# A change to a kernel

A Trainium2 kernel in raw Bass. Each change is traced through the code before it is run; then its result is given, and at the end why.

## The inputs

From the reference program:

~~~python
D_MODEL = 1024
BATCH = 1
SEQ = 512
DEPTH = 2
CHUNK = 64
HEAD_DIM = 64
ROT_DIM = HEAD_DIM // 4
ROPE_THETA = 500000.0
N_HEADS_A = 6
N_HEADS_B = 5
N_HEADS_C = 5
WIDTH_A = N_HEADS_A * HEAD_DIM
WIDTH_B = N_HEADS_B * HEAD_DIM
WIDTH_C = N_HEADS_C * HEAD_DIM
MIX_WIDTH = WIDTH_A + WIDTH_B + WIDTH_C
IDX_HEADS = 8
IDX_DIM = 64
TOPK_MAX = 256
PREV_CHUNKS = 8
BAND = (PREV_CHUNKS + 1) * CHUNK
REL_CLIP = 128
Q_BLOCK = 128
N_BRANCH = 3
FFN_HIDDEN = -(-8 * D_MODEL // (3 * 256)) * 256
RMS_EPS = 1e-6
FORGET_BIAS_LO = 2.0
FORGET_BIAS_HI = 6.0
SPLIT_SIZES = (WIDTH_A, WIDTH_A, WIDTH_A, IDX_HEADS * IDX_DIM, IDX_DIM, IDX_HEADS,
               3 * WIDTH_B, 3 * WIDTH_C, N_HEADS_C, N_BRANCH * D_MODEL)
IN_WIDTH = sum(SPLIT_SIZES)
CTX_LEN = 256
GRID_W = 64
POOL_WIDTH = 512
POOL_WINDOWS = (2, 4, 8, 16)
POOL_GROUPS = len(POOL_WINDOWS)
POOL_GC = POOL_WIDTH // POOL_GROUPS
N_HEADS = 4
V_DIM = 2 * HEAD_DIM
QK_WIDTH = N_HEADS * 2 * HEAD_DIM
ROPE_BASE = 10000.0
def setup_inputs(seed=0):
    out = dict(first_inputs(seed))
    for name, value in second_inputs(seed + 1).items():
        if name != "x":
            out[name + "_2"] = value
    return out
def setup_inputs(seed=0):
    import zlib
    import numpy as np
    out = dict(_drawn_inputs(seed))
    spreads = {}
    factors = {'ada_b': 3.679,
     'norm1_g': 4.099,
     'rel_bias': 3.373,
     'g_mix_2': 7.047,
     'g_mlp_2': 3.836,
     'lam_q2_2': 5.216,
     'g_subln_2': 8.0}
    for name, (base, spread) in spreads.items():
        noise = np.random.default_rng([zlib.crc32(name.encode()), seed]).standard_normal(out[name].shape)
        drawn = base * np.exp(spread * noise) if base else spread * noise
        out[name] = __import__('jax').numpy.asarray(drawn.astype(out[name].dtype))
    for name, factor in factors.items():
        out[name] = (out[name] * factor).astype(out[name].dtype)
    return out
~~~

## The kernel

This version passes the check below. Parts that the changes do not touch are left out, as marked.

~~~python
from contextlib import ExitStack
import numpy as np
import concourse.bass as bass
from concourse import mybir
from concourse.alu_op_type import AluOpType as ALU
F32 = mybir.dt.float32
F32R = mybir.dt.float32r
BF16 = mybir.dt.bfloat16
I32 = mybir.dt.int32
ACT = mybir.ActivationFunctionType
AX = mybir.AxisListType
P = 128
D = 1024
KT = D // P
T = 512
TT = T // P
TC = 256
TA = TC + T
HD = 64
# ... lines 20 to 24 left out
HA, HB, HC, HI = 6, 5, 5, 8
WA, WB, WC = HA * HD, HB * HD, HC * HD
OQA, OKA, OVA = 0, WA, 2 * WA
OQI = 3 * WA
# ... lines 29 to 38 left out
TQI, TKI, NT = 9, 13, 29
FCOL, WICOL = HD, 96
# ... lines 41 to 46 left out
DEPTH = 2
PAD = 8
UPAD = TA + 4 * PAD
REL_ROW = 512
SLOT = KT * 2 * P
# ... lines 52 to 60 stand in the diff
class Signal:
    def __init__(self, nc, scope, name, counts, step=1):
        self.sem, self.step, self.value = scope.enter_context(nc.semaphore(name)), step, 0
        self.counts = counts.setdefault(name, {})
    def up(self, *key):
        self.value += self.step
        self.counts[key] = self.value
        return self.sem, self.step
    def note(self, *key):
        self.counts[key] = self.value
    def at(self, *key):
        return self.sem, self.counts.get(key, self.step)
class Map:
    def __init__(self, nc, at):
        self.nc, self.at = nc, at
    def take(self, name, shape, dt=F32):
        size = int(np.prod(shape[1:])) * (2 if dt == BF16 else 4)
        t = self.nc.alloc_sbuf_tensor_at(name, shape, dt, offset=self.at)
        self.at += -(-size // 32) * 32
        return t
# ... lines 81 to 101 left out
ADA = ada_groups()
ADA_BANKS = {"start": (0, 2), "norm1": (3, 6), "norm2": (3, 6), "in1": (3, 6), "in2": (3, 6), "rope": (6, 7), "A": (6, 7), "B": (6, 7), "feed": (6, 7),
             "gm": (6, 7), "up2": (6, 7)}
ROUND = 8
TILES2 = {0: (("q", 1), ("k", 1), ("u", 3), ("u", 2)), 1: (("q", 2), ("k", 2), ("v", 1), ("p", 3)),
          2: (("p", 2), ("q", 3), ("k", 3), ("u", 1)), 3: (("u", 0), ("end", 0))}
FILL = {"index": [("A", "q", c) for c in range(3)],
# ... lines 109 to 118 stand in the diff
OUT2_AT = {3: 4, 4: 5, 7: 3, 8: 2, 9: 6, 11: 1, 13: 0}
CENTRE_IN = {("q", 2): 3, ("v", 1): 2, ("u", 0): 1}
# ... lines 121 to 126 left out
def out2_banks(n, last):
    return [(3, 4, 0, 1)[n % 4]] if last else [(3, 4, 5, 0, 1, 2)[(2 * n + s) % 6] for s in range(2)]
# ... lines 129 to 135 stand in the diff
        yield *item, FILL_BANKS[stage][n % len(FILL_BANKS[stage])]
# ... lines 137 to 148 stand in the diff
        for _ in range(done, (i + 1) * total // slots):
            next(steps)
        done = (i + 1) * total // slots
        if i == slots - 1:
            for _ in steps:
                pass
        yield
# ... lines 156 to 165 left out
    def matrix(key, w, c0, cols, kt=KT, r0=0):
# ... lines 167 to 252 left out
def program(nc, counts, a):
    tensor, vector, scalar, gpsimd, sync = nc.tensor, nc.vector, nc.scalar, nc.gpsimd, nc.sync
    scope = ExitStack()
    def signal(name, step=1):
        return Signal(nc, scope, name, counts, step)
    top = Map(nc, SBUF0)
    X = top.take("x", [P, KT, TA])
# ... lines 260 to 263 left out
    ident, perm, meanm, dup, dupperm, sel = (cst[:, n, :] for n in range(6))
    eps = top.take("eps", [P, 1])
    cond = top.take("cond", [P, KT, 32 + 3 * ROUND - 3])
    mod = top.take("mod", [P, 48, 3])
    ada_bias = top.take("ada_bias", [P, 2 * DEPTH, 48])
# ... lines 269 to 277 left out
    one = Map(nc, top.at)
    identb = one.take("identity_bf16", [P, P], BF16)
    causal = one.take("causal_bf16", [P, P], BF16)
    hh = one.take("h_hi", [P, KT, T], F32R)
    hl = one.take("h_lo", [P, KT, T], F32R)
    ropec = one.take("rope_cos", [P, T])
# ... lines 284 to 292 stand in the diff
    cond_in = tmp1.take("cond_in", [P, 3, KT])
    cond_sigmoid = tmp1.take("cond_sigmoid", [P, 3, KT])
    pos = tmp1.take("pos_int", [P, T], I32)
# ... lines 296 to 298 left out
    oh = mix.take("o_hi", [P, 8, T], F32R)
    ol = mix.take("o_lo", [P, 8, T], F32R)
    q_b = Map(nc, mix.at - 10 * 4 * T).take("q_b", [P, 2, T])
    k_b = Map(nc, mix.at - 2 * 4 * T).take("k_b", [P, 2, T])
    att = Map(nc, mix.at)
    maska = att.take("select_mask", [P, TT, T], BF16)
# ... lines 305 to 314 stand in the diff
    work_out = Map(nc, gat.at).take("squares_out", [P, 3, T])
# ... lines 316 to 346 left out
    psum = scope.enter_context(nc.psum_tensor("psum", [P, 8 * 512], F32))
    bank = [psum[:, 512 * n:512 * n + 512] for n in range(8)]
    bt = pcol[:, 2 * KT:2 * KT + NT]
    bg = pcol[:, 2 * KT + NT:]
    heads_c = slice(FCOL, FCOL + HC)
    F, z = (frow[heads_c, n, :] for n in range(2))
# ... lines 353 to 355 left out
    for n, (key, kt, cols, pieces) in enumerate(order):
        slab[key] = (n % RAW, n_split % 2, kt, cols)
# ... lines 358 to 364 stand in the diff
    tile = signal("tile_done")
    ada_row, ada_col = signal("ada_row_done"), signal("ada_columns_done")
# ... lines 367 to 377 stand in the diff
    rope_a, rope_b, gated = signal("rope_product_a"), signal("rope_product_b"), signal("gated")
    def part_of(work, n, x0, x1):
        at = 0 if work.shape[-1] == TA else TC
        return work[:, n, x0 - at:x1 - at]
    def queries(kind, t):
        return q_b[:, t, :] if kind == "B" and t < 2 else qk[:, t, :]
    def keys(kind, t):
        return k_b[:, t, :] if kind == "B" and t < 2 else qk[:, 3 + t, :]
    def values_of(kind, c):
        if kind == "B" and c < 2:
            return X[:, :, c * P:c * P + P].rearrange("p (n a) d -> p n a d", a=2)[:, :, 0, :]
        return val[:, :, c * P:c * P + P]
# ... lines 390 to 400 left out
        for n, (key, kt, cols, pieces) in enumerate(order):
# ... lines 402 to 414 left out
    def gpsimd_engine():
        used = [None, None]
        for n, (key, kt, cols, pieces) in enumerate(order):
# ... lines 418 to 424 left out
            for half, (c0, c1) in enumerate(((0, kt // 2 * cols), (kt // 2 * cols, size))):
                gpsimd.tensor_scalar(whi[:, r, c0:c1], raw[:, raw_slot, c0:c1], 1.0, 1.0, ALU.mult,
                                     ALU.mult).then_inc(*split_hi.up(*key, half))
                gpsimd.wait_ge(*split_hi.at(*key, half))
                gpsimd.tensor_tensor(wlo[:, r, c0:c1], raw[:, raw_slot, c0:c1], whi[:, r, c0:c1].bitcast(F32),
                                     ALU.subtract).then_inc(*split.up(*key, half))
            split.note(*key)
# ... lines 432 to 438 stand in the diff
            if not rounds:
                return
            def columns(r):
                layer, j = rounds[r][-1]
                tensor.wait_ge(*ada_moved.at(layer, j))
# ... lines 444 to 489 left out
        def linear(key, w, c, h, cuts, banks, rows=None, k0=0):
# ... lines 491 to 610 left out
        def turn_values(l, kind, c, bk):
            tensor.wait_ge(*moved.at(l, kind, "v", c))
            for j in range(TT):
# ... lines 614 to 634 stand in the diff
            def swap_query(n, bk):
# ... lines 636 to 683 left out
        def top(l):
            steps = ada_steps("rope", l)
            turns = iter(ROPE_ORDER)
            for n, (kind, which, c, bk) in enumerate(fill_banks("top")):
                for k, _ in enumerate(tile1(l, kind, which, c, bk)):
                    if (kind, which, c) in (("B", "v", 1), ("B", "q", 0)) and k in (0, 3, 6):
                        t = next(turns)
                        swap(qk[:, t, :], T, 4 + t // 3, (l, "A", t), perm, moved.at(l, "A", "qk"[t // 3], t % 3))
# ... lines 692 to 765 stand in the diff
            for jj in range(KT // 2):
                for br in range(3 if jj else 0):
                    w = split_slab((l, "gate", jj, br))
                    for q in range(2):
                        bk = q
                        linear((l, "gate", jj, br, q), w, q * P, (hh, hl), [(0, T)], [bk])
                        free[bk] = moved.at(l, "gate", jj, br, q)
# ... lines 773 to 781 stand in the diff
                        tensor.wait_ge(*free[bk])
# ... lines 783 to 861 left out
            def turn(u, j0):
                n, t, nk, _ = units[u]
                q, j1 = u % 2, min(j0 + 4, nk // P)
                if j0 >= j1:
                    return
                tensor.wait_ge(*normed.at(L, "2", u))
                tensor.wait_ge(*free[6])
                for j in range(j0, j1):
                    ins = tensor.transpose(bank[6][:, (j - j0) * P:(j - j0) * P + P], prob2[:, q, j * P:j * P + P], ident)
                ins.then_inc(*turned.up(L, "2", u, j0))
                turned.note(L, "2", u)
                free[6] = probt_out.at(L, "2", u, j0)
# ... lines 874 to 890 left out
                tensor.wait_ge(*squared.at(L, "head", n))
# ... lines 892 to 1071 left out
        tensor.wait_ge(*dve_misc.at("cond"))
        start = ada_steps("start")
        for _ in range(ROUND - 1):
# ... lines 1075 to 1085 left out
        units = []
# ... lines 1087 to 1091 left out
    def scalar_engine():
        def layer_columns(l):
            scalar.dma_start(pcol[:], a["cols1"][l]).then_inc(*loaded["cols"].up(l))
        scalar.dma_start(cst[:], a["consts"]).then_inc(*loaded["const"].up())
# ... lines 1096 to 1102 stand in the diff
        scalar.dma_start(ada_bias[:], a["ada_b_cols"].rearrange("l p n -> p l n")).then_inc(*loaded["ada_bias"].up())
        layer_columns(0)
        scalar.dma_start(X[:, :, TC:TA], a["x_t"].rearrange("(k p) t -> p k t", p=P)).then_inc(*loaded["x"].up())
        def ada_steps(name, l=None):
            bk, cols = ADA_BANKS[name]
            for r, slots in enumerate(ada_rounds(ADA[name if l is None else (name, l)])):
                for _ in slots:
                    yield
                scalar.wait_ge(*ada_row.at("ada", *slots[-1]))
                scalar.copy(ada_rows[:, r % 2, :], bank[bk][:, 0:256]).then_inc(*ada_moved.up(*slots[-1]))
                for slot in slots:
                    ada_moved.note(*slot)
            yield
# ... lines 1116 to 1180 left out
        def move_tile1(l, kind, which, c, bk):
# ... lines 1182 to 1189 left out
            elif which == "k":
                t0 = TILE_OF[kind, "k"] + c
                scalar.activation(keys(kind, c), bank[bk][:, :], ACT.Identity,
                                  bias=bt[:, t0:t0 + 1]).then_inc(*moved.up(*key))
            else:
# ... lines 1195 to 1201 left out
                scalar.activation(staged(kind, c), bank[bk][:, :], ACT.Identity,
                                  bias=bt[:, t0:t0 + 1]).then_inc(*moved.up(*key))
                late.append((kind, c, bk))
        def move_values1(l, kind, c, bk):
            src = bank[bk][:, :].rearrange("p (n c) -> p n c", n=TT)
            scalar.wait_ge(*turned.at(l, kind, "v", c))
            scalar.copy(values_of(kind, c), src).then_inc(*moved.up(l, kind, "vt", c))
        def forget_log(l):
            scalar.wait_ge(*dve_misc.at(l, "absf"))
            scalar.activation(F, F, ACT.Exp, scale=-1.0).then_inc(*act_misc.up(l, "expf"))
            scalar.wait_ge(*act_misc.at(l, "expf"))
# ... lines 1213 to 1223 stand in the diff
        def top(l):
            steps = ada_steps("rope", l)
            fill = fill1(l, "top")
            for n in range(len(FILL["top"])):
                for k in range(KT):
                    next(fill)
# ... lines 1230 to 1319 stand in the diff
                        g = gate_place(jj, 2 * br + q)
                        if jj == 0:
                            scalar.wait_ge(*moved.at(l, "gate", 0, br, q))
                            scalar.activation(g, g, ACT.Sigmoid).then_inc(*moved.up(l, "sigmoid", 0, br, q))
# ... lines 1324 to 1326 left out
                        scalar.activation(g, halved(q), ACT.Sigmoid,
                                          bias=bg[:, br * KT + jj * 2 + q:br * KT + jj * 2 + q + 1]).then_inc(
# ... lines 1329 to 1470 left out
            def exponential(u):
                n, t, nk, _ = units[u]
                nm, rs = stat2[:, u % 4, 0:2], stat2[:, u % 4, 2:4]
                scalar.wait_ge(*maxed.at(L, "2", u))
                if u >= 2:
                    scalar.wait_ge(*turned.at(L, "2", u - 2))
                scalar.activation(prob2[:, u % 2, 0:nk], psum[:, 0:nk], ACT.Exp, bias=nm[:, 0:1], accum_out=rs[:, 0:1])
                if u:
                    scalar.wait_ge(*normed.at(L, "2", u - 1))
                at = max(nk, 512)
                scalar.activation(second2[:, 0:nk], psum[:, at:at + nk], ACT.Exp, bias=nm[:, 1:2],
                                  accum_out=rs[:, 1:2]).then_inc(*probs.up(L, "2", u))
            def take_out(u, j0):
                n, t, nk, _ = units[u]
                j1 = min(j0 + 4, nk // P)
                if j0 >= j1:
                    return
                scalar.wait_ge(*turned.at(L, "2", u, j0))
                if j0 == 0 and u:
                    scalar.wait_ge(*weighted.at(L, "2", u - 1))
                scalar.copy(probt2[:, j0 * P:j1 * P], bank[6][:, 0:(j1 - j0) * P]).then_inc(*probt_out.up(L, "2", u, j0))
                probt_out.note(L, "2", u)
            def out(u):
                n, t, nk, is_tok = units[u]
                if t == TA // P - 1 or (not is_tok and t == 1):
                    c0, c1 = TOK if is_tok else CTX
                    scalar.wait_ge(*weighted.at(L, "2", u))
                    scalar.copy(q_t[:, n, c0:c1], bank[7][:, 0:c1 - c0]).then_inc(*moved.up(L, "o2", n, is_tok))
                    if is_tok:
                        x0 = TC if last else 0
                        scalar.wait_ge(*moved.at(L, "o2", n, 1))
                        scalar.activation(k_t[:, n, x0:TA], q_t[:, n, x0:TA], ACT.Square).then_inc(*squared.up(L, "head", n))
                        ended.append(head_norm(n))
# ... lines 1504 to 1610 left out
    def vector_engine():
# ... lines 1612 to 1624 left out
        def ada_finish(name, l=None):
# ... lines 1626 to 1807 left out
        def select(l):
# ... lines 1809 to 1813 left out
            vector.memset(maska[:, 0, 0:P], 0.0).then_inc(*dve_misc.up(l, "mask"))
            vector.wait_ge(*dve_misc.at(l, "mask"))
# ... lines 1816 to 1828 stand in the diff
                                            op1=ALU.max).then_inc(*dve_misc.up(l, "absf"))
            elif part == "sum":
                vector.wait_ge(*act_misc.at(l, "lnf"))
                vector.scalar_tensor_tensor(out=z, in0=z, scalar=0.0, in1=F, op0=ALU.min,
# ... lines 1833 to 1857 stand in the diff
                                   relt[:, 383:384].to_broadcast((P, 256))).then_inc(*dve_misc.up(l, "diagonals", h))
                vector.wait_ge(*dve_misc.at(l, "diagonals", h))
# ... lines 1860 to 1912 stand in the diff
                    g = [gate_place(jj, 2 * br + q) for br in range(3)]
                    for br in range(3):
                        vector.wait_ge(*tile.at(l, "branch", jj, q, br))
                        vector.wait_ge(*moved.at(l, "sigmoid", jj, br, q))
# ... lines 1917 to 1919 left out
                    vector.tensor_tensor(x[0], x[0], g[1], ALU.add).then_inc(*gated.up(l, jj, q, "sum"))
# ... lines 1921 to 1927 left out
        def residual(key, l, part, segs, then=()):
# ... lines 1929 to 2129 left out
            def maximum(u):
                n, t, nk, _ = units[u]
                vector.wait_ge(*scored.at(L, "2", u))
                vector.tensor_reduce(
                    stat2[:, u % 4, 0:2],
                    psum[:, 0:2 * max(nk, 512)].rearrange("p (m k) -> p m k", m=2)[:, :, 0:nk],
                    AX.X, ALU.max, negate=True).then_inc(*maxed.up(L, "2", u))
# ... lines 2137 to 2259 left out
def constants():
    ident = np.eye(P, dtype=np.float32)
# ... lines 2262 to 2266 left out
        sel[32 * g + np.arange(3 * ROUND), np.arange(3 * ROUND)] = 1.0
    consts = np.stack([ident, swap, np.full((P, P), 1.0 / D, np.float32), dup, dup @ swap, sel], 1)
# ... lines 2269 to 2277 stand in the diff
    freq = 10000.0 ** (-j / (HD // 4.0))
    angle = np.concatenate([(t // 64)[:, None] * freq, (t % 64)[:, None] * freq], -1).T
    place = np.tile(HEAD2_ROWS, P // HD)
    angle = angle[place % (HD // 2)]
    half = np.where(place < HD // 2, -1.0, 1.0)[:, None]
# ... lines 2283 to 2286 left out
            edge[:, g, 8 + e] = w / min(w, (8 - e) + w // 2)
# ... lines 2288 to 2294 stand in the diff
    def heads(o, hs):
        return [c for h in hs for c in head(o, h)]
    zero = [-1]
    cols = list(range(3 * WA)) + heads(OQI, range(HI))
# ... lines 2299 to 2352 left out
~~~

## The check

Each version is built for the chip and then run in the instruction-level simulator with its race detector on. The run must end, and the outputs must be finite and agree with the reference within bounds. A version can fail by a data race, a semaphore race, a deadlock, NaN or inf, wrong values, a read of memory that it has not written, or a refusal by the build. The simulator fills memory that was never written with NaN and refuses most reads of bytes that still belong to an earlier tile. The race detector takes semaphore waits and drains, with what follows from them, as order. Queue order serves between TensorE's matmuls and transposes, except in the row-tile case below; on another engine it does not order a compute instruction's write after an earlier compute instruction's read, whatever the distance. It also counts as data races, when nothing orders them, two engines on one PSUM bank and 32-partition quadrant, reads included; two matmuls from different row tiles of one tiling mode into one bank and quadrant; and two Pool instructions in which different Q7 cores both read or both write the same 16 partitions, the cores being counted from each operand's start partition. A wait on an engine's compute instruction covers its earlier compute instructions. Most reads of SBUF or PSUM bytes last written under another tensor's name are refused, padding included.

## Change 1, to the kernel above

~~~diff
--- before.py
+++ after.py
@@ -52,9 +52,12 @@
 RAW = 3
 SBUF0 = 16512
 KINDS = "ABC"
-HEADS = {"A": HA, "B": HB, "C": HC}
-HEAD_ORDER = {"A": tuple(range(HA)), "B": tuple(range(HB)), "C": (4, 0, 1, 2, 3)}
-LAST_VALUES = {"A": ("A", 2), "B": ("B", 1), "C": ("C", 2)}
+PAIRS = {"A": (("A", 0), ("A", 1), ("A", 2)), "B": (("B", 0), ("B", 1)), "C": (("C", 2), ("C", 0), ("C", 1))}
+BIAS_PLACE = {("B", 0): 0, ("B", 1): 1, ("B", 2): 2, ("B", 3): 3, ("B", 4): 0, ("C", 4): 1, ("C", 0): 2, ("C", 1): 3,
+              ("C", 2): 0, ("C", 3): 1}
+DIAGONALS_AT = {("A", 0): 0, ("A", 3): 1, ("A", 5): 2, ("A", 7): 3, ("B", 5): 4}
+PREPARE_AT = {("A", 2): 0, ("A", 4): 1, ("A", 6): 2, ("A", 8): 3, ("B", 6): 4}
+FORGET_LOADS_AT = {("B", 7): (4,), ("C", 1): (0, 1), ("C", 5): (2, 3)}
 BRANCH = ((0, 1, 2), (3, 4, 5), (6, 7, 5))
 CHUNKS1 = ((0, 8), (8, 8), (16, 6))
 CTX, TOK = (0, TC), (TC, TA)
@@ -109,10 +112,10 @@
         "top": [("A", which, c) for which in "vk" for c in range(3)] + [("B", "v", 0), ("B", "v", 1), ("B", "q", 0)],
         "A": [("B", "q", 1), ("B", "k", 0), ("B", "k", 1)],
         "B": ([("C", "v", c) for c in range(3)] + [("C", "q", 2), ("C", "k", 2), ("C", "q", 0), ("C", "q", 1), ("C", "k", 0),
-                                                  ("C", "fcol", 0), ("C", "k", 1)]),
+                                                  ("C", "k", 1)]),
         "C": [("gate", "", g) for g in range(6)]}
 FILL_BANKS = {"index": (7, 5, 6), "top": (0, 1, 2, 3), "A": (4, 5), "B": (4, 5), "C": (4, 5)}
-FORGET_AT = {("v", 2): "absolute", ("q", 2): "log", ("k", 2): "sum", ("k", 1): "columns"}
+FORGET_AT = {("v", 2): "absolute", ("q", 2): "log", ("k", 2): "sum", ("q", 0): "store"}
 ROPE_ORDER = (0, 3, 1, 4, 2, 5)
 STEPS2 = {"q": KT, "k": KT + 4, "u": KT, "p": 1, "v": 3 * KT, "end": 16}
 SPLIT2_AT = {0: 4, 1: 5, 2: 3, 3: 2, 6: 6, 7: 1, 10: 0}
@@ -129,7 +132,7 @@
 def steps2(head, last):
     return sum(STEPS2[kind] + (0 if last or kind not in "qu" else 4) for kind, m in TILES2[head])
 def fill_steps(stage):
-    return sum(1 if which == "fcol" else KT for _, which, _ in FILL[stage])
+    return KT * len(FILL[stage])
 def fill_banks(stage):
     n = 0
     for item in FILL[stage]:
@@ -137,12 +140,14 @@
         n += 1
 def fill_key(l, kind, which, c):
     return (l, "gate", 0, c // 2, c % 2) if kind == "gate" else (l, kind, which, c)
-def half_of(kind, h):
-    return 1 if (kind, h) == ("C", 4) else h % 2
-def out_tile(kind, h):
-    return 5 if h == 4 and kind != "A" else {"A": 0, "B": 3, "C": 6}[kind] + h // 2
-def tile_kind(kind, t):
-    return "C" if (kind, t) == ("B", 2) else kind
+def heads_of(kind, t):
+    return (("B", 4), ("C", 4)) if (kind, t) == ("C", 2) else ((kind, 2 * t), (kind, 2 * t + 1))
+def out_tile(kind, t):
+    return 5 if (kind, t) == ("C", 2) else {"A": 0, "B": 3, "C": 6}[kind] + t
+def pair_units(stage):
+    return [(p, *pair, i) for p, pair in enumerate(PAIRS[stage]) for i in range(TT)]
+def trickles(stage, s):
+    return s % 3 > 0 if stage == "A" else s > 0
 def pace(steps, total, slots):
     done = 0
     for i in range(slots):
@@ -284,9 +289,7 @@
     ropes = one.take("rope_sin", [P, T])
     pcol = one.take("layer_columns", [P, 2 * KT + NT + 3 * KT])
     wicol = one.take("index_weights", [P, TT, HI])
-    stat = one.take("softmax_stats", [P, 4, 4])
-    negsel = one.take("minus_row_select", [P, HC, P])
-    fcol = one.take("forget_columns", [P, TT, HC])
+    stat = one.take("softmax_stats", [P, 4, 8])
     bq = one.take("scaled_query_bias", [P, 3, 3])
     tmp1 = Map(nc, one.at)
     cm = tmp1.take("causal_f32", [P, P])
@@ -305,10 +308,11 @@
     staging_c = Map(nc, mix.at).take("staging_c", [P, 2, T])
     qk = att.take("qk", [P, 6, T])
     val = att.take("values", [P, TT, WA])
-    soft = att.take("softmax_buffers", [P, 8, T])
+    soft = att.take("softmax_buffers", [P, 10, T])
     relt = att.take("bias_diagonals", [P, 384])
     frow = att.take("forget", [P, 2, T])
-    alone, prob, probt, biast = (soft[:, n:n + 2, :] for n in (0, 2, 4, 6))
+    prob, probt, biast = soft[:, 0:4, :], soft[:, 4:6, :], soft[:, 6:10, :]
+    forget_rows = nc.dram_tensor("forget_rows", (DEPTH, HC, T), F32, kind="Internal").ap()
     gat = Map(nc, mix.at)
     yh = gat.take("y_hi", [P, KT, T], F32R)
     yl = gat.take("y_lo", [P, KT, T], F32R)
@@ -358,7 +362,7 @@
         n_split += key[0] != "ada"
     arrived = [signal(f"weights_arrived{r}", 16) for r in range(RAW)]
     loaded = {n: signal(f"loaded_{n}", 16) for n in
-              ("cond", "const", "causal", "ada_bias", "pos", "rope", "x", "ctx", "negsel", "cols", "diagonals", "g1",
+              ("cond", "const", "causal", "ada_bias", "pos", "rope", "x", "ctx", "forget_store", "forget_rows", "cols", "diagonals", "g1",
                "axial", "cols2", "pool", "g2")}
     stored = signal("stored", 16)
     split_hi, split = signal("weights_rounded"), signal("weights_split")
@@ -367,11 +371,11 @@
     meaned, swapped, scored, turned = (signal(n) for n in ("squares_summed", "swapped", "scored", "turned"))
     weighted, aside = signal("values_weighted"), signal("aside_done")
     moved, squared, rooted, h_hi = (signal(n) for n in ("moved_out", "squared", "rooted", "h_rounded"))
-    ada_moved, probs, probt_out, biased = (signal(n) for n in ("ada_row_out", "probabilities", "prob_t_out", "bias_made"))
+    ada_moved, probs, probt_out = (signal(n) for n in ("ada_row_out", "probabilities", "prob_t_out"))
     o_hi, hid_hi, act_misc = signal("o_rounded"), signal("hidden_rounded"), signal("act_aside")
     paired, inverted, scaled, h_lo = (signal(n) for n in ("squares_paired", "inverted", "scaled", "h_split"))
     mod_done, roped, indexed, found = (signal(n) for n in ("mod_done", "roped", "indexed", "found"))
-    padded, zeroed = signal("query_alone"), signal("other_half_zeroed")
+    zeroed = signal("other_half_zeroed")
     masked, maxed, normed, o_lo = (signal(n) for n in ("masked", "maxed", "normed", "o_split"))
     hid_lo, summed, dve_misc = signal("hidden_split"), signal("residual_added"), signal("dve_aside")
     spread = signal("root_spread")
@@ -432,7 +436,6 @@
     def tensor_engine():
         free = [dve_misc.at("init")] * 8
         tensor.wait_ge(*loaded["const"].at())
-        tensor.wait_ge(*loaded["negsel"].at())
         def ada_steps(name, l=None):
             rounds = ada_rounds(ADA[name if l is None else (name, l)])
             bk, cols = ADA_BANKS[name]
@@ -614,21 +617,9 @@
                 ins = tensor.transpose(bank[bk][:, j * P:j * P + P], staged(kind, c)[:, j * P:j * P + P], ident)
             ins.then_inc(*turned.up(l, kind, "v", c))
             free[bk] = moved.at(l, kind, "vt", c)
-        def forget_columns(l, bk):
-            tensor.wait_ge(*dve_misc.at(l, "F"))
-            tensor.wait_ge(*free[bk])
-            for j in range(TT):
-                ins = tensor.matmul(bank[bk][:, j * HC:j * HC + HC], F[:, j * P:j * P + P], ident[heads_c, heads_c],
-                                    start=j == 0, stop=j == TT - 1, skip_group_check=True)
-            ins.then_inc(*aside.up(l, "fcol"))
-            free[bk] = dve_misc.at(l, "fcol")
         def fill1(l, stage):
             for kind, which, c, bk in fill_banks(stage):
-                if which == "fcol":
-                    forget_columns(l, bk)
-                    yield
-                else:
-                    yield from tile1(l, kind, which, c, bk)
+                yield from tile1(l, kind, which, c, bk)
         def index(l):
             qi = [val[:].rearrange("p n c -> p (n c)")[:, T * n:T * n + T] for n in range(3)] + [frow[:, 0, :]]
             ki, ki_alone = soft[:, 5, :], soft[:, 6:8, :]
@@ -692,74 +683,68 @@
                 if n >= 2:
                     next(steps, None)
             finish(steps)
-        def attend(l, kind):
-            heads = HEADS[kind]
-            units = [(h, i) for h in HEAD_ORDER[kind] for i in range(TT)]
+        def attend(l, stage):
+            units = pair_units(stage)
             def scores(u):
-                h, i = units[u]
-                w, bk = (i + 1) * P, u % 2
+                _, kind, t, i = units[u]
+                w = (i + 1) * P
                 if i == 0:
-                    tensor.wait_ge(*padded.at(l, kind, h))
-                    tensor.wait_ge(*(roped.at(l, "A", 3 + h // 2) if kind == "A" else
-                                     moved.at(l, tile_kind(kind, h // 2), "k", h // 2)))
-                    if kind == "C":
-                        row_bank = 6 + u // TT % 2
-                        tensor.wait_ge(*free[row_bank])
-                        tensor.matmul(bank[row_bank][:, :], negsel[heads_c, h, :], F, start=True,
-                                      stop=True).then_inc(*aside.up(l, "nf", h))
-                        free[row_bank] = biased.at(l, u + TT - 1)
-                tensor.wait_ge(*free[bk])
-                q_ = alone[:, half_of(kind, h), i * P:i * P + P]
-                k_ = keys(kind, h // 2)[:, 0:w]
-                if kind == "A":
-                    if u == 0:
-                        tensor.wait_ge(*masked.at(l))
-                    tensor.matmul(bank[bk][:, 0:w], identb[:], maska[:, i, 0:w], start=True, stop=False)
-                    ins = tensor.matmul(bank[bk][:, 0:w], q_, k_, start=False, stop=True)
-                elif kind == "B":
-                    ins = tensor.matmul(bank[bk][:, 0:w], q_, k_, start=True, stop=True)
-                else:
-                    tensor.matmul(bank[bk][:, 0:w], q_, k_, start=True, stop=False, skip_group_check=True)
-                    ins = tensor.matmul(bank[bk][:, w - P:w], identb[:], causal[:], start=False, stop=True,
-                                        skip_group_check=True)
-                ins.then_inc(*scored.up(l, kind, u))
-                free[bk] = probs.at(l, kind, u)
-            def turn(u):
-                i, q = units[u][1], u % 2
-                tensor.wait_ge(*normed.at(l, kind, u))
+                    for which, at in (("q", t), ("k", 3 + t)):
+                        tensor.wait_ge(*(roped.at(l, "A", at) if kind == "A" else moved.at(l, kind, which, t)))
+                tensor.wait_ge(*free[0])
+                tensor.wait_ge(*free[1])
+                heads = heads_of(kind, t)
+                for m, (head_kind, _) in enumerate(heads):
+                    rows = slice(HD * m, HD * m + HD)
+                    ins = tensor.matmul(bank[m][:, 0:w], queries(kind, t)[rows, i * P:i * P + P], keys(kind, t)[rows, 0:w],
+                                        start=True, stop=head_kind == "B", skip_group_check=True)
+                if u == 0 and stage == "A":
+                    tensor.wait_ge(*masked.at(l))
+                for m, (head_kind, _) in enumerate(heads):
+                    if head_kind == "A":
+                        ins = tensor.matmul(bank[m][:, 0:w], identb[:], maska[:, i, 0:w], start=False, stop=True,
+                                            skip_group_check=True)
+                    elif head_kind == "C":
+                        ins = tensor.matmul(bank[m][:, w - P:w], identb[:], causal[:], start=False, stop=True,
+                                            skip_group_check=True)
+                ins.then_inc(*scored.up(l, stage, u))
+                free[0] = free[1] = probs.at(l, stage, u, 1)
+            def turn(u, m):
+                i, q = units[u][3], 2 * (u % 2) + m
+                tensor.wait_ge(*normed.at(l, stage, u, m))
                 tensor.wait_ge(*free[2])
                 for j in range(i + 1):
                     ins = tensor.transpose(bank[2][:, j * P:j * P + P], prob[:, q, j * P:j * P + P], ident)
-                ins.then_inc(*turned.up(l, kind, u))
-                free[2] = probt_out.at(l, kind, u)
+                ins.then_inc(*turned.up(l, stage, u, m))
+                free[2] = probt_out.at(l, stage, u, m)
             def values(u):
-                (h, i), q = units[u], u % 2
-                tensor.wait_ge(*probt_out.at(l, kind, u))
+                p, kind, t, i = units[u]
+                for m in range(2):
+                    tensor.wait_ge(*probt_out.at(l, stage, u, m))
                 if i == 0:
                     tensor.wait_ge(*free[3])
-                    if (kind, h) == ("B", 4):
-                        tensor.wait_ge(*moved.at(l, "C", "vt", 2))
+                    tensor.wait_ge(*moved.at(l, kind, "vt", t))
                 for j in range(i + 1):
-                    ins = tensor.matmul(bank[3][:, i * P:i * P + P], values_of(kind, h // 2)[:, j, :],
-                                        probt[:, q, j * P:j * P + P], start=j == 0, stop=j == i)
-                ins.then_inc(*weighted.up(l, kind, u))
+                    for m in range(2):
+                        rows = slice(HD * m, HD * m + HD)
+                        ins = tensor.matmul(bank[3][rows, i * P:i * P + P], values_of(kind, t)[:, j, rows],
+                                            probt[:, m, j * P:j * P + P], start=j == 0, stop=j == i)
+                ins.then_inc(*weighted.up(l, stage, u))
                 if i == TT - 1:
-                    free[3] = o_lo.at(l, kind, h)
-            steps = ada_steps(kind, l) if kind != "C" else iter(())
-            fill = pace(fill1(l, kind), fill_steps(kind), len(units) + 2)
-            scores(0)
-            for u in range(len(units) + 2):
-                if u == 2:
-                    values_kind, c = LAST_VALUES[kind]
-                    tensor.wait_ge(*moved.at(l, values_kind, "vt", c))
-                if u + 1 < len(units):
-                    scores(u + 1)
-                next(fill)
-                if 1 <= u <= len(units):
-                    turn(u - 1)
-                if u >= 2:
-                    values(u - 2)
-                if u % 5 in (1, 3):
+                    free[3] = o_lo.at(l, stage, p)
+            steps = ada_steps(stage, l) if stage != "C" else iter(())
+            fill = pace(fill1(l, stage), fill_steps(stage), 3 * len(units))
+            for s in range(len(units) + 1):
+                if s < len(units):
+                    scores(s)
+                for part in range(3):
+                    next(fill, None)
+                    if s:
+                        if part < 2:
+                            turn(s - 1, part)
+                        else:
+                            values(s - 1)
+                if trickles(stage, s):
                     next(steps, None)
             finish(steps)
         def branches(l):
@@ -773,9 +758,9 @@
                     tile.note("slab", l, "gate", jj, br)
                 for br in range(3):
                     if jj == 0:
-                        tensor.wait_ge(*o_lo.at(l, KINDS[br], HEAD_ORDER[KINDS[br]][-1]))
+                        tensor.wait_ge(*o_lo.at(l, KINDS[br], len(PAIRS[KINDS[br]]) - 1))
                         if br == 1:
-                            tensor.wait_ge(*o_lo.at(l, "C", 4))
+                            tensor.wait_ge(*o_lo.at(l, "C", 0))
                     hi, lo = split_slab((l, "branch", jj, br))
                     for q in range(2):
                         bk = 2 + 3 * q + br
@@ -1096,7 +1081,6 @@
         for m, name in enumerate(("c_cols", "c2_cols", "cctx_cols")):
             scalar.dma_start(cond_in[:, m, :], a[name]).then_inc(*loaded["cond"].up())
         scalar.dma_start(cm[:], a["causal"]).then_inc(*loaded["causal"].up())
-        scalar.dma_start(negsel[heads_c], a["negsel"]).then_inc(*loaded["negsel"].up())
         scalar.dma_start(pos[:], a["positions"].to_broadcast((P, T))).then_inc(*loaded["pos"].up())
         scalar.wait_ge(*dve_misc.at("init"))
         scalar.dma_start(small[:, 0, 0:2], a["rope_cols"]).then_inc(*loaded["rope"].up())
@@ -1213,11 +1197,14 @@
             scalar.activation(F, F, ACT.Ln, bias=1.0).then_inc(*act_misc.up(l, "lnf"))
         def fill1(l, stage):
             for kind, which, c, bk in fill_banks(stage):
-                for k in range(1 if which == "fcol" else KT):
+                for k in range(KT):
                     if k == 3 and late:
                         move_values1(l, *late.pop())
                     if k == 4 and kind == "C" and FORGET_AT.get((which, c)) == "log":
                         forget_log(l)
+                    if k == 4 and kind == "C" and FORGET_AT.get((which, c)) == "store":
+                        scalar.wait_ge(*dve_misc.at(l, "F"))
+                        scalar.dma_start(forget_rows[l], F).then_inc(*loaded["forget_store"].up(l))
                     if k == KT - 1:
                         move_tile1(l, kind, which, c, bk)
                     yield
@@ -1230,90 +1217,61 @@
                 if n >= 2:
                     next(steps, None)
             finish(steps)
-        def attend(l, kind):
-            heads = HEADS[kind]
-            units = [(h, i) for h in HEAD_ORDER[kind] for i in range(TT)]
-            def bias(u):
-                (h, i), q = units[u], u % 2
-                w = (i + 1) * P
-                if i == 0:
-                    scalar.wait_ge(*aside.at(l, "nf", h))
-                    if u == 0:
-                        scalar.wait_ge(*dve_misc.at(l, "fcol"))
-                        scalar.wait_ge(*maxed.at(l, "B", HB * TT - 1))
+        def attend(l, stage):
+            units = pair_units(stage)
+            def exponential(u, m):
+                _, kind, t, i = units[u]
+                w, q = (i + 1) * P, 2 * (u % 2) + m
+                scalar.wait_ge(*maxed.at(l, stage, u, m))
                 if u >= 2:
-                    scalar.wait_ge(*maxed.at(l, kind, u - 2))
-                scalar.activation(biast[:, q, 0:w], bank[6 + u // TT % 2][:, 0:w], ACT.Identity,
-                                  bias=fcol[:, i, h:h + 1]).then_inc(*biased.up(l, u))
-            def exponential(u):
-                w, q, bk = (units[u][1] + 1) * P, u % 2, u % 2
-                nm, rs = stat[:, u % 4, 0:1], stat[:, u % 4, 1:2]
-                src, scale = bank[bk][:, 0:w], 1.0 if kind == "A" else -1.0
-                scalar.wait_ge(*maxed.at(l, kind, u))
-                if u >= 2:
-                    scalar.wait_ge(*turned.at(l, kind, u - 2))
-                scalar.activation(prob[:, q, 0:w], src, ACT.Exp, bias=nm, scale=scale,
-                                  accum_out=rs).then_inc(*probs.up(l, kind, u))
-            def take_out(u):
-                w, q = (units[u][1] + 1) * P, u % 2
-                scalar.wait_ge(*turned.at(l, kind, u))
-                if u >= 2:
-                    scalar.wait_ge(*weighted.at(l, kind, u - 2))
-                scalar.copy(probt[:, q, 0:w], bank[2][:, 0:w]).then_inc(*probt_out.up(l, kind, u))
+                    scalar.wait_ge(*turned.at(l, stage, u - 2, m))
+                scalar.activation(prob[:, q, 0:w], bank[m][:, 0:w], ACT.Exp, bias=stat[:, u % 4, m:m + 1],
+                                  scale=1.0 if kind == "A" else -1.0,
+                                  accum_out=stat[:, u % 4, 2 + m:3 + m]).then_inc(*probs.up(l, stage, u, m))
+            def take_out(u, m):
+                w = (units[u][3] + 1) * P
+                scalar.wait_ge(*turned.at(l, stage, u, m))
+                if u:
+                    scalar.wait_ge(*weighted.at(l, stage, u - 1))
+                scalar.copy(probt[:, m, 0:w], bank[2][:, 0:w]).then_inc(*probt_out.up(l, stage, u, m))
             def out(u):
-                h, i = units[u]
+                p, kind, t, i = units[u]
                 if i == TT - 1:
-                    p0, t = HD * half_of(kind, h), out_tile(kind, h)
-                    scalar.wait_ge(*weighted.at(l, kind, u))
-                    scalar.copy(oh[p0:p0 + HD, t, :], bank[3][p0:p0 + HD, :]).then_inc(*o_hi.up(l, kind, h))
-            def pad(n):
-                h = HEAD_ORDER[kind][n]
-                half = half_of(kind, h)
-                p0 = HD * half
-                if kind == "A":
-                    scalar.wait_ge(*zeroed.at(l))
-                    scalar.wait_ge(*roped.at(l, "A", h // 2))
-                else:
-                    scalar.wait_ge(*moved.at(l, tile_kind(kind, h // 2), "q", h // 2))
-                if n >= 2:
-                    scalar.wait_ge(*scored.at(l, kind, TT * (n - 2) + TT - 1))
-                elif kind != "A":
-                    before = KINDS[KINDS.index(kind) - 1]
-                    scalar.wait_ge(*scored.at(l, before, HEADS[before] * TT - 1))
-                scalar.copy(alone[p0:p0 + HD, half, :],
-                            queries(kind, h // 2)[p0:p0 + HD, :]).then_inc(*padded.up(l, kind, h))
-            steps = ada_steps(kind, l) if kind != "C" else iter(())
-            fill = pace(fill1(l, kind), fill_steps(kind), len(units) + 2)
-            pad(0)
-            if kind == "A":
-                diagonals(l, 0)
-            if kind == "C":
-                bias(0)
-            for u in range(len(units) + 2):
-                if u + 1 < len(units):
-                    if kind == "B" and units[u + 1][1] == 1 and units[u + 1][0] + 1 < heads:
-                        diagonals(l, units[u + 1][0] + 1)
-                    if kind == "C":
-                        bias(u + 1)
-                if u < len(units):
-                    exponential(u)
-                    if u % TT == 1 and u // TT + 1 < heads:
-                        pad(u // TT + 1)
-                next(fill)
-                if 1 <= u <= len(units):
-                    take_out(u - 1)
-                if u >= 2:
-                    out(u - 2)
-                if u % 5 in (1, 3):
+                    scalar.wait_ge(*weighted.at(l, stage, u))
+                    scalar.copy(oh[:, out_tile(kind, t), :], bank[3][:, :]).then_inc(*o_hi.up(l, stage, p))
+            steps = ada_steps(stage, l) if stage != "C" else iter(())
+            fill = pace(fill1(l, stage), fill_steps(stage), 3 * len(units))
+            for s in range(len(units) + 1):
+                if (stage, s) in DIAGONALS_AT:
+                    diagonals(l, DIAGONALS_AT[stage, s])
+                for part in range(3):
+                    next(fill, None)
+                    if s:
+                        if part < 2:
+                            take_out(s - 1, part)
+                        else:
+                            out(s - 1)
+                    if s < len(units) and part < 2:
+                        exponential(s, part)
+                for h in FORGET_LOADS_AT.get((stage, s), ()):
+                    forget_load(l, h)
+                if trickles(stage, s):
                     next(steps, None)
             finish(steps)
+        def forget_load(l, h):
+            place = BIAS_PLACE["C", h]
+            scalar.wait_ge(*loaded["forget_store"].at(l))
+            scalar.wait_ge(*(maxed.at(l, "C", TT - 1, 1) if h in (2, 3) else
+                             maxed.at(l, "B", TT - 1, 1) if h == 4 else maxed.at(l, "B", 2 * TT - 1, 1)))
+            scalar.dma_start(biast[:, place, :],
+                             forget_rows[l, h:h + 1, :].to_broadcast((P, T))).then_inc(*loaded["forget_rows"].up(l, h))
         def diagonals(l, h):
             if h:
                 scalar.wait_ge(*dve_misc.at(l, "diagonals", h - 1))
             src = bass.AP(a["rel"].tensor, l * (HB * REL_ROW) + h * REL_ROW, [[1, P], [1, 384]])
             scalar.dma_start(relt[:], src).then_inc(*loaded["diagonals"].up(l, h))
         def branches(l):
-            scalar.wait_ge(*weighted.at(l, "C", HC * TT - 1))
+            scalar.wait_ge(*weighted.at(l, "C", len(PAIRS["C"]) * TT - 1))
             for jj in range(KT // 2):
                 for br in range(3):
                     for q in range(2):
@@ -1816,13 +1774,10 @@
             vector.memset(maska[0:CHUNK, 0, CHUNK:P], NEG).then_inc(*masked.up(l))
         def top(l):
             select(l)
-            vector.wait_ge(*masked.at(l))
-            vector.memset(alone[HD:P, 0, :], 0.0)
-            vector.memset(alone[0:HD, 1, :], 0.0).then_inc(*zeroed.up(l))
             for t in ROPE_ORDER:
                 rope(qk[:, t, :], 4 + t // 3, (l, "A", t), moved.at(l, "A", "qk"[t // 3], t % 3))
             ada_finish("rope", l)
-        def forget(l, part, bk):
+        def forget(l, part):
             if part == "absolute":
                 vector.wait_ge(*moved.at(l, "f"))
                 vector.scalar_tensor_tensor(out=F, in0=z, scalar=-1.0, in1=z, op0=ALU.mult,
@@ -1833,25 +1788,17 @@
                                             op1=ALU.subtract).then_inc(*dve_misc.up(l, "logf"))
                 vector.wait_ge(*dve_misc.at(l, "logf"))
                 vector.tensor_tensor_scan(F, small[heads_c, 8, 0:1].to_broadcast((HC, T)), z, 0.0, ALU.mult,
-                                          ALU.add).then_inc(*dve_misc.up(l, "F"))
-            elif part == "columns":
-                vector.wait_ge(*aside.at(l, "fcol"))
-                vector.tensor_copy(fcol[:].rearrange("p n h -> p (n h)"),
-                                   bank[bk][:, 0:TT * HC]).then_inc(*dve_misc.up(l, "fcol"))
+                                          ALU.subtract).then_inc(*dve_misc.up(l, "F"))
         def fill1(l, stage):
-            column_bank = None
             for kind, which, c, bk in fill_banks(stage):
-                if which == "fcol":
-                    column_bank = bk
-                for k in range(1 if which == "fcol" else KT):
+                for k in range(KT):
                     if k == 4 and kind == "C" and (which, c) in FORGET_AT:
-                        forget(l, FORGET_AT[which, c], column_bank)
+                        forget(l, FORGET_AT[which, c])
                     yield
-        def attend(l, kind):
-            heads = HEADS[kind]
-            units = [(h, i) for h in HEAD_ORDER[kind] for i in range(TT)]
+        def attend(l, stage):
+            units = pair_units(stage)
             def prepare(h):
-                bias = biast[:, h % 2, :]
+                bias = biast[:, BIAS_PLACE["B", h], :]
                 vector.wait_ge(*loaded["diagonals"].at(l, h))
                 vector.tensor_copy(bias[:, 256:512], relt[:, 256:0:-1])
                 vector.tensor_copy(bias[:, 0:256],
@@ -1860,53 +1807,55 @@
                 vector.memset(bias[0:CHUNK, 448:512], NEG).then_inc(*dve_misc.up(l, "band", h))
                 vector.wait_ge(*dve_misc.at(l, "band", h))
             def maximum(u):
-                h, i = units[u]
-                w, q, bk = (i + 1) * P, u % 2, u % 2
-                nm = stat[:, u % 4, 0:1]
-                vector.wait_ge(*scored.at(l, kind, u))
+                _, kind, t, i = units[u]
+                w, nm = (i + 1) * P, stat[:, u % 4, 0:2]
+                vector.wait_ge(*scored.at(l, stage, u))
                 if kind == "A":
-                    ins = vector.tensor_reduce(nm, bank[bk][:, 0:w], AX.X, ALU.max, negate=True)
-                else:
-                    if kind == "B":
-                        extra = biast[:, h % 2, T - w:T]
-                    else:
-                        extra = biast[:, q, 0:w]
-                        vector.wait_ge(*biased.at(l, u))
-                    ins = vector.tensor_tensor_reduce(out=bank[bk][:, 0:w], in0=bank[bk][:, 0:w], in1=extra, scale=-1.0,
-                                                      scalar=3e38, op0=ALU.add, op1=ALU.min, accum_out=nm)
-                ins.then_inc(*maxed.up(l, kind, u))
+                    vector.tensor_reduce(nm, psum[:, 0:1024].rearrange("p (m k) -> p m k", m=2)[:, :, 0:w], AX.X, ALU.max,
+                                         negate=True).then_inc(*maxed.up(l, stage, u, 0))
+                    maxed.note(l, stage, u, 1)
+                    return
+                for m, head in enumerate(heads_of(kind, t)):
+                    bias = biast[:, BIAS_PLACE[head], :]
+                    if head[0] == "C" and i == 0 and (head[1] == 4 or m == 0):
+                        vector.wait_ge(*loaded["forget_rows"].at(l, 4 if head[1] == 4 else head[1] + 1))
+                    vector.tensor_tensor_reduce(out=bank[m][:, 0:w], in0=bank[m][:, 0:w],
+                                                in1=bias[:, T - w:T] if head[0] == "B" else bias[:, 0:w], scale=-1.0,
+                                                scalar=3e38, op0=ALU.add, op1=ALU.min,
+                                                accum_out=nm[:, m:m + 1]).then_inc(*maxed.up(l, stage, u, m))
             def normalise(u):
-                w, q = (units[u][1] + 1) * P, u % 2
-                rs, rr = stat[:, u % 4, 1:2], stat[:, u % 4, 2:3]
-                vector.wait_ge(*probs.at(l, kind, u))
-                vector.reciprocal(rr, rs).then_inc(*inverted.up(l, kind, u))
-                vector.wait_ge(*inverted.at(l, kind, u))
-                vector.tensor_scalar(prob[:, q, 0:w], prob[:, q, 0:w], rr, None,
-                                     ALU.mult).then_inc(*normed.up(l, kind, u))
+                w, q = (units[u][3] + 1) * P, 2 * (u % 2)
+                rs, rr = stat[:, u % 4, 2:4], stat[:, u % 4, 4:6]
+                for m in range(2):
+                    vector.wait_ge(*probs.at(l, stage, u, m))
+                vector.reciprocal(rr, rs).then_inc(*inverted.up(l, stage, u))
+                vector.wait_ge(*inverted.at(l, stage, u))
+                for m in range(2):
+                    vector.tensor_scalar(prob[:, q + m, 0:w], prob[:, q + m, 0:w], rr[:, m:m + 1], None,
+                                         ALU.mult).then_inc(*normed.up(l, stage, u, m))
             def out(u):
-                h, i = units[u]
+                p, kind, t, i = units[u]
                 if i == TT - 1:
-                    p0, t = HD * half_of(kind, h), out_tile(kind, h)
-                    vector.wait_ge(*o_hi.at(l, kind, h))
-                    vector.tensor_tensor(ol[p0:p0 + HD, t, :], bank[3][p0:p0 + HD, :], oh[p0:p0 + HD, t, :].bitcast(F32),
-                                         ALU.subtract).then_inc(*o_lo.up(l, kind, h))
-            fill = pace(fill1(l, kind), fill_steps(kind), len(units) + 2)
-            if kind == "B":
-                prepare(0)
-            for u in range(len(units) + 2):
-                if u + 1 < len(units) and kind == "B" and units[u + 1][1] == 0:
-                    prepare(units[u + 1][0])
-                if u < len(units):
-                    maximum(u)
-                next(fill)
-                if 1 <= u <= len(units):
-                    normalise(u - 1)
-                if u >= 2:
-                    out(u - 2)
-            if kind != "C":
-                ada_finish(kind, l)
+                    t = out_tile(kind, t)
+                    vector.wait_ge(*o_hi.at(l, stage, p))
+                    vector.tensor_tensor(ol[:, t, :], bank[3][:, :], oh[:, t, :].bitcast(F32),
+                                         ALU.subtract).then_inc(*o_lo.up(l, stage, p))
+            fill = pace(fill1(l, stage), fill_steps(stage), 3 * len(units))
+            for s in range(len(units) + 1):
+                if s < len(units):
+                    maximum(s)
+                for part in range(3):
+                    next(fill, None)
+                    if part == 1 and s < len(units):
+                        normalise(s)
+                if (stage, s) in PREPARE_AT:
+                    prepare(PREPARE_AT[stage, s])
+                if s:
+                    out(s - 1)
+            if stage != "C":
+                ada_finish(stage, l)
         def branches(l):
-            vector.wait_ge(*weighted.at(l, "C", HC * TT - 1))
+            vector.wait_ge(*weighted.at(l, "C", len(PAIRS["C"]) * TT - 1))
             for jj in range(KT // 2):
                 for q in range(2):
                     x = [halved(2 + 3 * q + br) for br in range(3)]
@@ -2269,9 +2218,6 @@
     d = np.arange(P) % HD
     inv = np.where(d < 16, 500000.0 ** (-(d % 8) / 8.0), 0.0)
     sign = np.where(d < 8, -1.0, np.where(d < 16, 1.0, 0.0))
-    negsel = np.zeros((HC, HC, P), np.float32)
-    for h in range(HC):
-        negsel[h, h] = -1.0
     causal = np.where(np.arange(P)[None, :] <= np.arange(P)[:, None], 0.0, NEG)
     t = np.arange(T)
     j = np.arange(HD // 4)
@@ -2288,7 +2234,7 @@
     second = {"cos2": np.cos(angle).astype(np.float32), "sin2": (np.sin(angle) * half).astype(np.float32),
               "edge": edge}
     return {**second, "consts": np.ascontiguousarray(consts), "rope_cols": np.stack([inv, sign], 1).astype(np.float32),
-            "negsel": negsel, "causal": causal.astype(np.float32)}
+            "causal": causal.astype(np.float32)}
 def packed_columns():
     def head(o, h):
         return list(range(o + h * HD, o + h * HD + HD))
~~~

### Trace

**Step 1. Hunks.**
- Constants: pairs of heads replace single heads. `BIAS_PLACE` maps heads onto four bias slots, and the schedule tables are new.
- `FILL["B"]` loses `fcol`, and `FORGET_AT` gains "store".
- Helpers: `heads_of`, `out_tile`, `pair_units` and `trickles` are new or rewritten.
- SBUF: `negsel` and `fcol` go, `stat` widens to 8, and `soft` goes from 8 to 10 rows. `prob` gets 4 rows, `probt` 2 and `biast` 4. `forget_rows` is a new DRAM tensor.
- Signals: `biased`, `padded` and `negsel` go. `forget_store` and `forget_rows` come.
- Tensor `attend`: 64-row score matmuls into banks 0 and 1, transposes into bank 2, half-column value matmuls into bank 3.
- Scalar: two exponentials per unit, the forget store and loads, no pads.
- Vector: no zeroing of `alone`, a subtracting scan, early `prepare`, paired maxima.
- `branches`: waits keyed by pair. The host constant `negsel` goes.

**Step 2. Space.** Before `mix`, 2560 + 96 bytes go and 64 come, which is 2592 fewer. `att` gains 4096. Its end therefore moves by about +1504 bytes. The lines that bound the total are left out, so no sum can be formed. `frow` and `relt` move up by 4096 inside `att`.

Could a fixed-address gate buffer now lie under `frow` in stage C? `gate_place` is left out. By stage C, F has been stored and the scalar queue has waited on `forget_store`, while `relt` is dead after `prepare(4)`. Nothing printed shows a conflict.

**Step 3. Score matmuls.** For m=0, rows 0:64 write bank 0. For m=1, rows 64:128 write bank 1. The two row tiles never share a bank. The mask matmuls then use all 128 rows, which is another tiling mode. `start=True` on the first clears the bank over all four quadrants (M=128), and the mask adds with `start=False`.

In stage B the increment sits on the m=1 matmul. Does it cover m=0? The Trainium skill's TensorE page has matmuls completing in program order, and a wait covers earlier instructions. `free[0] = free[1] = probs.at(..., 1)` covers exponential 0 as well, since it is earlier on the same engine.

**Step 4. Value matmuls.** `bank[3][rows, ...]` with 64 output columns at partition 0 or 64 makes column tiles. For i=3 the order is j=0 m=0 start, j=0 m=1 start, j=1 m=0, and so on. Would the second start wipe the first sum? The PSUM page confines the clear to the written quadrants: m=1 clears quadrants 2 and 3 only, m=0 quadrants 0 and 1. Earlier i columns lose bits but keep data. Each pair begins after `free[3]`, the `o_lo` of the previous pair, which follows `o_hi`.

**Step 5. Rotation of `prob`, `probt`, `stat`.** Unit 0 uses `prob` 0 and 1, unit 1 uses 2 and 3, and unit 2 uses 0 and 1 after `turned.at(u-2, m)`. `probt` m is rewritten after `weighted.at(u-1)`. At u=0 of stage B that wait is absent, but `out(11)` of stage A waited on `weighted(11)` (i=3).

For `stat`, rr of unit 4 overwrites that of unit 0. Same-queue order is not enough on Vector. However `scored(4)` comes from Tensor after it waited on `normed(0,1)`, so the earlier read is ordered. Stage lengths 12, 8 and 12 keep reuse at least four units apart across stages.

**Step 6. Step order, looking for a cycle.** At s=1 Tensor runs scores(1) after probs(0,1), turn(0,0) after normed(0,0), turn(0,1) after probt_out(0,0), then values(0). Scalar runs take_out(0,0), exponential(1,0), take_out(0,1), exponential(1,1). Vector runs maximum(1), then normalise(1). Each wait is on an earlier step or an earlier part. At s=12 only take-out, values and out remain.

Fills: A has 24 steps over 36 slots, B 72 over 24, C 48 over 36. All three engines pace equally, and slot 24 of B drains the rest. `next(fill, None)` tolerates the extra calls.

**Step 7. Forget chain.** In B, "absolute" is step 20 (slot 6), "log" step 28 (slot 9), "sum" step 36 (slot 12, s=4) and "store" step 44 (slot 14, s=4). Each waits on the one before. Load 4 at (B,7) waits on the store. On Vector "store" matches no branch of `forget`, so it does nothing.

Sign: the scan gives 1·state − z, the negated cumulative log. The old bias was F_i − F_j. F_i is constant along a row, and the maximum is taken with the bias in, so softmax cancels it. Magnitudes suit fp32.

**Step 8. Bias slots.**
- `prepare(4)` at (B,6) overwrites slot 0, last read as B0 at unit 3. Vector has waited on `probs(3, ...)`, and Scalar on `maxed(3, ...)`, which orders that read.
- Load C4 goes into slot 1 after `maxed(B,3,1)`.
- Loads 0 and 1 go into slots 2 and 3 after `maxed(B,7,1)`.
- Loads 2 and 3 go into slots 0 and 1 after `maxed(C,3,1)`.

All four match the last readers.

**Step 9. Shared DMA semaphore.** `forget_rows` counts 16 (h=4), 32, 48, 64, 80. Vector waits for 16 at C unit 0. Can load 0 help meet it? That load is issued at scalar step 1 after exponential(1,0), which needs `maxed(C,1)`, later than that wait. The wait for 48 needs both loads in flight in full. Loads 2 and 3 come at scalar s=5 after `maxed(5)`, past the unit-4 wait. Unit 8 waits for 80. No foreign increment can satisfy any of them.

**Step 10. Early diagonals.** `diagonals(0)` at (A,0) lost the `roped` wait in front of it. Vector scratch of the index stage is not fully printed. Scalar's last top move follows Tensor's later swaps, and these reuse banks 4 and 5 after earlier rope products, so Vector appears past `select`. At (A,3), h=1 waits for `prepare(0)` at vector step 2; (A,5), (A,7) and (B,5) follow likewise.

`prepare(0)` overwrites `soft` row 6, the index keys. `scored(A,0)` already orders Tensor's reads of it.

**Step 11. Overlays and outputs.** `q_b` lies on `oh` tiles 6 and 7, `k_b` on `ol` tiles 6 and 7. A and B write tiles 0 to 4. Pair (C,2) writes 5, and (C,0) writes 6 only after B has ended. Half 0 of tile 5 is B4 and half 1 is C4, as before. `branches` waits for the last pair of each kind and, for tile 5, for `o_lo(C,0)`.

**Step 12. Slab order.** `trickles` changes when ada slabs are consumed: eight trickles in A, eight in B. The list `order` is left out, so whether three raw slots still suffice cannot be shown; `finish` drains the remainder on both engines.

**Step 13. Weighing.** No printed line gives a fault. The riskiest new access is the DMA of forget rows into `biast`, closed by the `maxed` waits in `forget_load` and Vector's wait on `loaded["forget_rows"]`. What remains is the unseen slab order, the space total and the gate placement. The forecast is a pass.

Verdict before the run: it passes the check (chance of passing: 77 in 100).

### Result

The version passed the check. It also gave the right result on a Trainium2 chip.

## Why change 1 passed

A near version failed with a semaphore race:

~~~text
SemaphoreRace: DVE (I-25285) waits for semaphore $112 loaded_forget_rows >= 32, which can be met by Activation (I-21812) (incremented it to 32) and also by Activation (I-21815) (incremented it to 48): on hardware the wait may pass after either.
~~~

From that version to this one:

~~~diff
--- before.py
+++ after.py
@@ -1818,6 +1818,6 @@
                 for m, head in enumerate(heads_of(kind, t)):
                     bias = biast[:, BIAS_PLACE[head], :]
-                    if head[0] == "C" and i == 0:
-                        vector.wait_ge(*loaded["forget_rows"].at(l, head[1]))
+                    if head[0] == "C" and i == 0 and (head[1] == 4 or m == 0):
+                        vector.wait_ge(*loaded["forget_rows"].at(l, 4 if head[1] == 4 else head[1] + 1))
                     vector.tensor_tensor_reduce(out=bank[m][:, 0:w], in0=bank[m][:, 0:w],
                                                 in1=bias[:, T - w:T] if head[0] == "B" else bias[:, 0:w], scale=-1.0,
~~~

The riskiest spot is the one semaphore `loaded_forget_rows` shared by five DMAs per layer. In the first layer `forget_load` counts 16 for h=4, then 32, 48, 64 and 80 for h=0 to 3. `FORGET_LOADS_AT` issues 0 and 1 back to back at `("C", 1)`, and 2 and 3 at `("C", 5)`, with no wait on completion between them.

The near version waited `.at(l, head[1])`: 32 for head 0. The message says exactly this: `>= 32` can be met by I-21812 or by I-21815, which by the counts 32 and 48 are the loads of heads 0 and 1. Increments from both loads can fill the count before load 0 has fully landed. The Trainium skill's DMA page warns of it: with two DMAs in flight on one semaphore, partial completions of the later fill the earlier one's count.

Here `head[1] + 1` under `m == 0` waits for 48 at unit 4 and 80 at unit 8, the total of everything in flight. Head 4 waits for 16 alone. Loads 0 and 1 are issued after `exponential(1, 0)`, which needs `maxed` of unit 1, past that wait; loads 2 and 3 likewise follow the wait for 48. The deciding rule comes from the skill page and the message.

The trace in hindsight. The forecast was right. Step 9 decided it: it ran the counts 16 to 80, placed each load against Vector's waits, and noted that the wait for 48 needs both loads in full. Two sentences of step 6 are inexact. `take_out(s - 1, 0)` waits on `turn(s - 1, 0)` of the same step and part, so not every wait is on an earlier one; there is still no cycle, because that turn waits only on work that does not need this take-out. At s=12 the transposes of `turn(11, m)` also remain. Step 10's claim that Vector "appears past `select`" is inference over left-out lines, and steps 2 and 12 rested on unseen `gate_place`, space and `order` lines. The pass settles the space total and the slab order for this version; the simulator run shows no race from the earlier `diagonals(0)`.

To carry over. When several DMAs are issued together on one semaphore, check that each consumer waits for the total of all those in flight, and that each later load is issued only after that wait has passed or after the loads it counts have completed.
